# A change to a kernel

A Trainium2 kernel in Tile. Each change is traced through the code before it is run; then its result is given, and at the end why.

## The inputs

From the reference program:

~~~python
D_MODEL = 1024
BATCH = 1
SEQ = 2048
DEPTH = 1
D_MIX = D_MODEL
CONV_CH = D_MIX // 2
CONV_WIDTH = 31
FOX_HEADS = 8
FOX_HEAD_DIM = 64
FOX_WIDTH = FOX_HEADS * FOX_HEAD_DIM
Q_BLOCK = 128
N_MEM = 256
MEM_HEADS = 4
MEM_HEAD_DIM = 128
MEM_INNER = MEM_HEADS * MEM_HEAD_DIM
D_FF = 4 * D_MODEL
EPS = 1e-6
NEG_INF = -1e30
IN_COLS = 2 * CONV_CH + 3 * FOX_WIDTH + FOX_HEADS
kernel_name = "hymba_conformer_fox_sandwich_memory"
_drawn_inputs = setup_inputs
def setup_inputs(seed: int = 0) -> dict:
    key = jax.random.key(seed)
    ks = jax.random.split(key, 24)
    nrm = lambda k, shape, fan_in: jax.random.normal(k, shape, jnp.float32) * (fan_in ** -0.5)
    gain = lambda k, shape: 1.0 + 0.05 * jax.random.normal(k, shape, jnp.float32)
    small = lambda k, shape: 0.02 * jax.random.normal(k, shape, jnp.float32)
    L = DEPTH
    return {
        "x": jax.random.normal(ks[0], (BATCH, SEQ, D_MODEL), jnp.float32),
        "mem": jax.random.normal(ks[1], (BATCH, N_MEM, D_MODEL), jnp.float32),
        "norm_mix_pre": gain(ks[2], (L, D_MODEL)),
        "norm_mix_post": gain(ks[3], (L, D_MODEL)),
        "w_in": nrm(ks[4], (L, D_MODEL, IN_COLS), D_MODEL),
        "b_forget": jax.random.uniform(ks[5], (L, FOX_HEADS), jnp.float32, 1.0, 5.0),
        "conv_w": nrm(ks[6], (L, CONV_WIDTH, CONV_CH), CONV_WIDTH),
        "conv_b": small(ks[7], (L, CONV_CH)),
        "conv_ln_g": gain(ks[8], (L, CONV_CH)),
        "conv_ln_b": small(ks[9], (L, CONV_CH)),
        "w_out": nrm(ks[10], (L, D_MIX, D_MODEL), D_MIX),
        "norm_mem_pre": gain(ks[11], (L, D_MODEL)),
        "norm_mem_post": gain(ks[12], (L, D_MODEL)),
        "norm_memkv": gain(ks[13], (L, D_MODEL)),
        "w_mq": nrm(ks[14], (L, D_MODEL, MEM_INNER), D_MODEL),
        "w_mk": nrm(ks[15], (L, D_MODEL, MEM_INNER), D_MODEL),
        "w_mv": nrm(ks[16], (L, D_MODEL, MEM_INNER), D_MODEL),
        "w_mo": nrm(ks[17], (L, MEM_INNER, D_MODEL), MEM_INNER),
        "norm_mlp_pre": gain(ks[18], (L, D_MODEL)),
        "norm_mlp_post": gain(ks[19], (L, D_MODEL)),
        "w_up": nrm(ks[20], (L, D_MODEL, D_FF), D_MODEL),
        "w_down": nrm(ks[21], (L, D_FF, D_MODEL), D_FF),
    }
def setup_inputs(seed=0):
    import zlib
    import numpy as np
    out = dict(_drawn_inputs(seed))
    spreads = {}
    factors = {'conv_ln_b': 4.148}
    for name, (base, spread) in spreads.items():
        noise = np.random.default_rng([zlib.crc32(name.encode()), seed]).standard_normal(out[name].shape)
        drawn = base * np.exp(spread * noise) if base else spread * noise
        out[name] = __import__('jax').numpy.asarray(drawn.astype(out[name].dtype))
    for name, factor in factors.items():
        out[name] = (out[name] * factor).astype(out[name].dtype)
    return out
~~~

## The kernel

This version passes the check below. Parts that the changes do not touch are left out, as marked.

~~~python
from contextlib import ExitStack
import numpy as np
import concourse.bass as bass
import concourse.tile as tile
from concourse import mybir
from concourse._compat import with_exitstack
from concourse.masks import make_identity
F32 = mybir.dt.float32
F32R = mybir.dt.float32r
AF = mybir.ActivationFunctionType
ALU = mybir.AluOpType
AX = mybir.AxisListType
PSUM = bass.MemoryType.PSUM
DRAM = bass.MemoryType.DRAM
P = 128
S = 2048
D = 1024
KT = D // P
TC = 512
NCH = S // TC
HALF = 1024
NH = 8
DH = 64
CONV = 31
PAD = CONV - 1
CCH = 512
NMEM = 256
MH = 4
DFF = 4096
EPS = 1e-6
NEG = -1e30
QB = 256
BUFS = {
    "wr": 2, "wh": 2, "wl": 2, "xh": 1, "xl": 1,
    "mk": 6, "bk": 7, "vk": 1,
    "mu": 5, "bu": 2, "bp": 2,
    "ms": 4, "bs": 3, "vs": 3,
    "mm": 2, "sc": 2, "pt": 2, "o": 1, "stat": 1,
}
MAIN = dict(k="mk", u="mu", u2="mu", s="ms", ps="mm", tp="mm", pv="mm", w=("wh", "wl"))
SIDE = dict(k="bk", u="bu", u2="bp", s="bs", ps="sc", tp="pt", pv="o", w=("xh", "xl"))
class Trunk:
    def __init__(self, ctx, tc, ins, out):
        self.tc = tc
        self.nc = tc.nc
        self.i = ins
        self.out = out
        self.n = 0
        pool = lambda name, **kw: ctx.enter_context(tc.tile_pool(name=name, bufs=1, **kw))
        self.cpool = pool("const")
        self.sb = pool("sb")
        self.pp = pool("ps", space=PSUM)
        self.dr = pool("dr", space=DRAM)
    def _t(self, pool, shape, dt, tag, bufs, name):
        self.n += 1
        return pool.tile(shape, dt, name=f"{name}_{self.n}", tag=tag, bufs=bufs)
    def tile(self, tag, shape, dt=F32, name="t"):
        return self._t(self.sb, shape, dt, tag, BUFS[tag], name)
    def ps(self, tag, shape=(P, TC)):
        return self._t(self.pp, list(shape), F32, tag, BUFS[tag], tag)
    def st(self, shape, dt=F32, name="st"):
        return self._t(self.sb, shape, dt, "st", 16, name)
    def dram(self, shape, dt=F32, name="d"):
        self.n += 1
        return self.dr.tile(shape, dt, name=f"{name}_{self.n}", tag=f"{name}_{self.n}")
    def load(self, dst, src):
        self.nc.gpsimd.dma_start(dst, src)
    def store(self, dst, src):
        self.nc.sync.dma_start(dst, src)
    def add(self, out, a, b):
        self.nc.vector.tensor_tensor(out=out, in0=a, in1=b, op=ALU.add)
    def mul(self, out, a, b):
        self.nc.vector.tensor_tensor(out=out, in0=a, in1=b, op=ALU.mult)
    def split(self, hi, lo, x):
        self.nc.scalar.copy(hi, x)
        self.nc.vector.tensor_tensor(out=lo, in0=x, in1=hi.bitcast(F32), op=ALU.subtract)
    def scaled_split(self, hi, lo, x, s):
        self.nc.scalar.activation(hi, x, AF.Copy, scale=s)
        self.nc.vector.scalar_tensor_tensor(
            out=lo, in0=x, scalar=s, in1=hi.bitcast(F32), op0=ALU.mult, op1=ALU.subtract)
    def weight(self, src, shape, into=None, g=MAIN):
        raw = self.tile("wr", [P] + shape, F32, "wr")
        self.nc.sync.dma_start(raw, src)
        if into is None:
            hi, lo = [self.tile(t, [P] + shape, F32R, t) for t in g["w"]]
        else:
            hi, lo = into
        self.split(hi, lo, raw)
        return hi, lo
    def wtiles(self, src, g=MAIN):
        wh, wl = self.weight(src, [KT, P], g=g)
        return [(wh[:, k], wl[:, k]) for k in range(KT)]
    def mm3(self, ps, lhs, rhs, first=True, last=True):
        mm = self.nc.tensor.matmul
        n = len(lhs)
        for j, ((ah, al), (bh, bl)) in enumerate(zip(lhs, rhs)):
            mm(ps, ah, bh, start=first and j == 0, stop=False)
            mm(ps, ah, bl, start=False, stop=False)
            mm(ps, al, bh, start=False, stop=last and j == n - 1)
    def square_sum(self, ss, x, first, tag):
        if first:
            self.nc.scalar.activation(ss, x, AF.Square)
        else:
            sq = self.tile(tag, list(x.shape), name="sq")
            self.nc.scalar.activation(sq, x, AF.Square)
            self.add(ss, ss, sq)
    def token_mean(self, ss, ones, w=TC):
        ps = self.ps("stat")
        n = w // P
        for t in range(n):
            self.nc.tensor.matmul(ps[:, t : t + 1], ss[:, t * P : (t + 1) * P], ones[:, 0:1],
                                  start=True, stop=True)
        return ps[:, :n]
    def token_rstd(self, ss, ones, w=TC):
        m = self.token_mean(ss, ones, w)
        r = self.st([P, w // P], name="rstd")
        self.nc.scalar.activation(r, m, AF.Sqrt, bias=self.eps, scale=1.0)
        self.nc.vector.reciprocal(r, r)
        return r
    def spread(self, r, tag):
        n = r.shape[1]
        dg = self.tile(tag, [P, n, P], name="diag")
        self.mul(dg, self.ident.unsqueeze(1).to_broadcast([P, n, P]), r.unsqueeze(2).to_broadcast([P, n, P]))
        ps = self.ps("stat")
        self.nc.tensor.matmul(ps[:, : n * P], self.ones, dg.rearrange("p n q -> p (n q)"), start=True, stop=True)
        return ps[:, : n * P]
    @staticmethod
    def ktiles(hl):
        his, los = hl
        return [(his[k // 4][:, k % 4], los[k // 4][:, k % 4]) for k in range(KT)]
    def pair8(self, w, name, tags):
        ts = [self.tile(tag, [P, 4, w], F32R, name) for tag in tags]
        return ts[0::2], ts[1::2]
    def setup(self):
        nc, i = self.nc, self.i
        ct = lambda shape, name, dt=F32: self.cpool.tile(shape, dt, name=name)
        self.ident = ct([P, P], "ident")
        make_identity(nc, self.ident)
        self.ones = ct([P, P], "ones")
        nc.vector.memset(self.ones, 1.0)
        self.onesD = ct([P, 1], "onesD")
        nc.vector.memset(self.onesD, 1.0 / D)
        self.onesC = ct([P, P], "onesC")
        nc.vector.memset(self.onesC, 1.0 / CCH)
        self.eps = ct([P, 1], "eps")
        nc.vector.memset(self.eps, EPS)
        self.g = ct([P, 7, KT], "gains")
        self.cw = ct([P, 4, CONV], "convw")
        self.cvec = ct([P, 3, 4], "cvec")
        self.bf = ct([NH, 1], "bf")
        self.wf = ct([P, KT, 64], "wf", F32R)
        self.carry = ct([NH, 1], "carry")
        self.rs = {c: ct([P, NH, 4], f"rs{c}") for c in range(NCH)}
        self.d_u = [self.dram([P, PAD + S], name="du") for _ in range(4)]
        self.d_cu = [self.dram([P, 4, TC], name="dcu") for _ in range(NCH)]
        self.d_att = [[self.dram([P, TC], name="datt") for _ in range(NCH)] for _ in range(4)]
        self.d_k = [[self.dram([2, 2, DH, HALF], name="dk") for _ in range(2)] for _ in range(4)]
        self.d_q = [[self.dram([2, 2, DH, TC], name="dq") for _ in range(NCH)] for _ in range(4)]
        self.d_v = [self.dram([NH, P, 8, P], name="dv") for _ in range(2)]
        self.d_nc = [self.dram([NH, HALF], name="dnc") for _ in range(2)]
        self.d_rs = [self.dram([NH, TC], name="drs") for _ in range(NCH)]
        self.d_mk = self.dram([P, MH, 2, NMEM], name="dmk")
        self.d_mv = self.dram([P, 2, 2, MH * P], name="dmv")
        self.d_x1 = [self.dram([P, KT, TC], name="dx1") for _ in range(NCH)]
        self.d_x2 = [self.dram([P, KT, TC], name="dx2") for _ in range(NCH)]
    def setup_late(self):
        nc, i = self.nc, self.i
        self.load(self.cw, i["conv_w"])
        self.load(self.cvec, i["cvec"])
        self.load(self.bf, i["b_forget"])
        nc.vector.memset(self.wf.bitcast(F32), 0.0)
        raw = self.tile("vs", [P, KT, NH], name="wfraw")
        self.load(raw, i["w_f"])
        nc.scalar.copy(self.wf[:, :, 0:NH], raw)
        nc.vector.tensor_tensor(out=self.wf[:, :, 32 : 32 + NH], in0=raw,
                                in1=self.wf[:, :, 0:NH].bitcast(F32), op=ALU.subtract)
        z = self.st([P, PAD], name="zpad")
        nc.vector.memset(z, 0.0)
        for t in range(4):
            self.store(self.d_u[t][:, :PAD], z)
    def mem_load(self):
        m = [self.tile("bu", [P, 4, NMEM], name="mem") for _ in range(2)]
        for b in range(2):
            self.nc.sync.dma_start(m[b], self.i["mem"][4 * b : 4 * b + 4].rearrange("k p t -> p k t"))
        return m
    def x_load(self, c, dma, tag):
        xs = []
        for b in range(2):
            t = self.tile(tag, [P, 4, TC], name="x")
            dma(t, self.i["x"][4 * b : 4 * b + 4, :, c * TC : (c + 1) * TC].rearrange("k p t -> p k t"))
            xs.append(t)
        return xs
    def normed(self, out, xs, g, w, tags, stag="ms"):
        nc = self.nc
        ss = self.tile(stag, [P, w], name="nss")
        for k in range(KT):
            self.square_sum(ss, xs[k // 4][:, k % 4], k == 0, stag)
        yield 4
        r = self.spread(self.token_rstd(ss, self.onesD, w), stag)
        yield 1
        hl = self.pair8(w, "h", tags)
        for k in range(KT):
            x = xs[k // 4][:, k % 4]
            nc.vector.scalar_tensor_tensor(out=x, in0=x, scalar=g[:, k : k + 1], in1=r,
                                           op0=ALU.mult, op1=ALU.mult)
            if k % 2:
                sl = slice(k % 4 - 1, k % 4 + 1)
                self.split(hl[0][k // 4][:, sl], hl[1][k // 4][:, sl], xs[k // 4][:, sl])
                yield 2.4
        out.extend(self.ktiles(hl))
    def mem_stage(self, mt):
        nc, i = self.nc, self.i
        mk = self.tile("bk", [P, MH, 2, NMEM], F32R, name="mk")
# ... lines 214 to 220 left out
        mv = self.tile("bk", [P, 2, 2, MH * P], F32R, name="mv")
        pss = [self.ps("sc") for _ in range(2)]
# ... lines 223 to 232 left out
    def mix_in(self, h, ht, late=None):
# ... lines 234 to 239 left out
        for b in range(2):
            wv = []
            for q in range(2):
                wv.append([self.tile("mu", [P, 4, 256], F32R, name="wv") for _ in range(2)])
                self.weight(i["w_v"][b, q], [4, 256], wv[q])
            wk = [(wv[k // 4][0][:, k % 4], wv[k // 4][1][:, k % 4]) for k in range(KT)]
            for t in range(8):
# ... lines 247 to 249 left out
                v = self.tile("ms", [P, 4, 2, DH], F32R, name="v")
# ... lines 251 to 256 left out
    def glu(self, h, t, ht, late):
# ... lines 258 to 260 left out
        for j in range(2):
# ... lines 262 to 266 left out
            sig = self.tile("ms", [P, TC], name="sig")
# ... lines 268 to 284 left out
    def qk(self, h, t, ht):
        nc, i = self.nc, self.i
        for base in (12, 8):
            w = self.wtiles(i["w_in"][base + t])
            for j in range(2):
                ps = self.ps("mm")
                self.mm3(ps, w, ht[j])
                o = self.tile("mu", [P, 2, TC], F32R, name="qk")
# ... lines 293 to 298 left out
    def conv_push(self, c, t):
        nc = self.nc
        box = {}
        def begin():
            if t == 0:
                self.acc = self.tile("vk", [P, 4, TC], name="acc")
            box["u"] = u = self.tile("vs", [P, PAD + TC], name="cu")
            self.load(u, self.d_u[t][:, c * TC : (c + 1) * TC + PAD])
            nc.vector.tensor_scalar(
                out=self.acc[:, t], in0=u[:, 0:TC], scalar1=self.cw[:, t, 0:1],
                scalar2=self.cvec[:, 0, t : t + 1], op0=ALU.mult, op1=ALU.add)
        def tap(w):
            a = self.acc[:, t]
            nc.vector.scalar_tensor_tensor(
                out=a, in0=box["u"][:, w : w + TC], scalar=self.cw[:, t, w : w + 1], in1=a,
                op0=ALU.mult, op1=ALU.add)
# ... lines 315 to 319 left out
    def conv_norm(self, c):
        nc = self.nc
        acc = self.acc
        box = {}
        def mean():
            tot = self.tile("vs", [P, TC], name="tot")
            t2 = self.tile("vs", [P, TC], name="tot2")
            self.add(tot, acc[:, 0], acc[:, 1])
            self.add(t2, acc[:, 2], acc[:, 3])
            self.add(tot, tot, t2)
            box["mu"] = self.ps("stat")
            nc.tensor.matmul(box["mu"], self.onesC, tot, start=True, stop=True)
        def center(t):
            if t == 0:
                box["ss"] = self.tile("vs", [P, TC], name="lss")
            a = acc[:, t]
            nc.vector.tensor_tensor(out=a, in0=a, in1=box["mu"], op=ALU.subtract)
            self.square_sum(box["ss"], a, t == 0, "vs")
            if t == 3:
                box["r"] = self.token_rstd(box["ss"], self.onesC)
        def finish(t):
            if t == 0:
                box["r"] = self.spread(box["r"], "vs")
            a = acc[:, t]
            self.mul(a, a, box["r"])
            nc.scalar.activation(a, a, AF.Silu, bias=self.cvec[:, 2, t : t + 1],
                                 scale=self.cvec[:, 1, t : t + 1])
            if t == 3:
                self.store(self.d_cu[c], acc)
        self.bg.insert(0, (c, 1.8, mean))
        for t in range(4):
            self.bg.insert(1 + t, (c, 1.2, lambda t=t: center(t)))
        for t in range(4):
            self.bg.insert(5 + t, (c, 0.9, lambda t=t: finish(t)))
    def gate(self, h, ht):
        nc = self.nc
        W = HALF
        z, e, u, ln = [self.tile("mu", [NH, W], name="gate") for _ in range(4)]
# ... lines 358 to 369 left out
        nc.scalar.activation(e, e, AF.Exp, scale=-1.0)
# ... lines 371 to 384 left out
    def attend(self, chunks):
        nc = self.nc
        L = TC * (chunks[-1] + 1)
        small = L <= HALF
        pend = None
        for hd in range(NH):
            t, e = hd // 2, hd % 2
            if small:
                kv = self.tile("bk", [P, 2, L], F32R, name="kv")
                ks, v = kv[:, 0], kv[:, 1].rearrange("p (t d) -> p t d", d=P)
            else:
                ks = self.tile("bk", [P, L], F32R, name="ks")
                v = self.tile("bk", [P, L // P, P], F32R, name="vv")
            bias = self.tile("bk", [P, L], name="bias")
            for g in range((L + HALF - 1) // HALF):
                w = min(HALF, L - g * HALF)
                sl = slice(g * HALF, g * HALF + w)
                self.load(ks[:, sl], self.d_k[t][g][e, :, :, :w].rearrange("l d t -> (l d) t"))
                self.load(bias[:, sl], self.d_nc[g][hd : hd + 1, :w].to_broadcast([P, w]))
                self.load(v[:, 8 * g : 8 * g + w // P], self.d_v[g][hd, :, : w // P])
            for c in chunks:
                q = self.tile("bu", [P, 2, TC], F32R, name="q")
                for l in range(2):
                    for r in range(2):
                        self.load(q[r * DH : (r + 1) * DH, l], self.d_q[t][c][e, l])
                for b in range(TC // QB):
                    rows = []
                    sc = self.scores(c, hd, b, ks, bias, q, small, rows)
                    pv = self.values(*pend) if pend is not None else iter(())
                    for cost in sc:
                        yield cost
                        cost = next(sc, None)
                        if cost is not None:
                            yield cost
# ... lines 419 to 424 left out
        for c in chunks:
            flat = self.rs[c].rearrange("p a b -> p (a b)")
            nc.vector.reciprocal(flat, flat)
            ps = self.ps("stat")
            nc.tensor.transpose(ps[:32, :P], flat, self.ident)
            rt = self.tile("bs", [32, P], name="rt")
            nc.scalar.copy(rt, ps[:32, :P])
            self.store(self.d_rs[c].rearrange("a (b c) -> (a b) c", c=P), rt)
    def scores(self, c, hd, b, ks, bias, q, small, rows):
        nc = self.nc
        L = c * TC + (b + 1) * QB
        dg = self.tile("bs", [P, 2, QB], name="dg")
        nc.gpsimd.affine_select(
            out=dg, in_=bias[:, L - QB : L].unsqueeze(1).to_broadcast([P, 2, QB]),
            pattern=[[P, 2], [-1, QB]], compare_op=ALU.is_ge, fill=NEG, base=0, channel_multiplier=1)
        if small:
            pr = self.tile("bk", [P, 2, HALF], name="prow")
            rows += [pr[:, 0, :L], pr[:, 1, :L]]
        else:
            rows += [self.tile("bk", [P, L], name="prow") for _ in range(2)]
        mx = self.st([P, 2, 9], name="mx")
        for t in range(2):
            p = rows[t]
            qs = slice(b * QB + t * P, b * QB + (t + 1) * P)
            n = 0
            for k0 in range(0, L, TC):
                w = min(TC, L - k0)
                ps = self.ps("sc")
                nc.tensor.matmul(ps[:, :w], q[:, 0, qs], ks[:, k0 : k0 + w], start=True, stop=False)
                nc.tensor.matmul(ps[:, :w], q[:, 1, qs], ks[:, k0 : k0 + w], start=False, stop=True)
                d0 = max(L - QB, k0)
                parts = []
                if min(d0, k0 + w) > k0:
                    parts.append((k0, min(d0, k0 + w), bias[:, k0 : min(d0, k0 + w)]))
                if k0 + w == L:
                    parts.append((d0, L, dg[:, t]))
                for (a, z, bi) in parts:
                    nc.vector.tensor_tensor_reduce(
                        out=p[:, a:z], in0=ps[:, a - k0 : z - k0], in1=bi, op0=ALU.add, op1=ALU.max,
                        scale=1.0, scalar=-3e38, accum_out=mx[:, t, n : n + 1])
                    n += 1
                if k0 + w == L:
                    nm = mx[:, t, 8:9]
                    nc.vector.tensor_reduce(nm, mx[:, t, :n], axis=AX.X, op=ALU.max, negate=True)
                    nc.scalar.activation(p, p, AF.Exp, bias=nm, scale=1.0,
                                         accum_out=self.rs[c][:, hd, 2 * b + t : 2 * b + t + 1])
                yield 0.43 * w / TC
    def values(self, c, hd, b, prow, v):
        nc = self.nc
        L = c * TC + (b + 1) * QB
        e = hd % 2
        nk = L // P
        o = self.ps("o")[:, :QB]
        prev = None
        for k0 in range(0, nk + 2, 2):
            cur = None
            if k0 < nk:
# ... lines 482 to 486 left out
                pp = self.tile("bp", [P, 2, 2, QB], F32R, name="pp")
# ... lines 488 to 498 left out
        tmp = self.tile("bs", [P, QB], name="otmp")
        mine, other = slice(e * DH, (e + 1) * DH), slice((1 - e) * DH, (2 - e) * DH)
        nc.scalar.copy(tmp[mine], o[other])
        self.add(tmp[mine], o[mine], tmp[mine])
        self.store(self.d_att[hd // 2][c][mine, b * QB : (b + 1) * QB], tmp[mine])
    def take_y(self, ps, ys, f, g, ss, tag):
        self.nc.scalar.activation(ys[f // 4][:, f % 4], ps, AF.Copy, scale=g[:, f : f + 1])
        self.square_sum(ss, ps, f == 0, tag)
    def residual(self, g, ys, ss, xsrc, dst):
        r = self.token_rstd(ss, self.onesD)
        yield 1.5
        r = self.spread(r, g["s"])
        yield 1
        for k in range(KT):
            y = ys[k // 4][:, k % 4]
            x = self.tile(g["s"], [P, TC], name="xr")
            self.load(x, xsrc(k))
            self.mul(y, y, r)
            self.add(y, y, x)
            if k % 4 == 3:
                self.store(dst[:, k - 3 : k + 1], ys[k // 4])
            yield 1.2
    def mix_out(self, c, g):
        nc, i = self.nc, self.i
        hl = self.pair8(TC, "cat", [g["k"]] * 4)
        cu = self.tile(g["k"], [P, 4, TC], name="cu")
        self.load(cu, self.d_cu[c])
        self.split(hl[0][0], hl[1][0], cu)
        yield 2.2
        at = self.tile(g["k"], [P, 4, TC], name="at")
        for t in range(4):
            self.load(at[:, t], self.d_att[t][c])
            rb = self.tile(g["s"], [P, TC], name="rb")
            for e in range(2):
                self.load(rb[e * DH : (e + 1) * DH],
                          self.d_rs[c][2 * t + e : 2 * t + e + 1].to_broadcast([DH, TC]))
            self.mul(at[:, t], at[:, t], rb)
            if t % 2:
                sl = slice(t - 1, t + 1)
                self.split(hl[0][1][:, sl], hl[1][1][:, sl], at[:, sl])
                yield 2.4
        kt = self.ktiles(hl)
        ys = [self.tile(g["k"], [P, 4, TC], name="y") for _ in range(2)]
        ss = self.tile(g["s"], [P, TC], name="ss")
        for f in range(KT):
            w = self.wtiles(i["w_out"][f], g)
            ps = self.ps(g["ps"])
            self.mm3(ps, w, kt)
            self.take_y(ps, ys, f, self.g[:, 1], ss, g["s"])
            yield 5.2
        yield from self.residual(g, ys, ss, lambda k: i["x"][k, :, c * TC : (c + 1) * TC], self.d_x1[c])
        h2 = self.pair8(TC, "h2", [g["k"]] * 4)
        s2 = self.tile(g["s"], [P, TC], name="s2s")
        for k in range(KT):
            x = ys[k // 4][:, k % 4]
            self.scaled_split(h2[0][k // 4][:, k % 4], h2[1][k // 4][:, k % 4], x, self.g[:, 2, k : k + 1])
            self.square_sum(s2, x, k == 0, g["s"])
            yield 1.2
        sc = self.token_rstd(s2, self.onesD)
        nc.vector.tensor_scalar(out=sc, in0=sc, scalar1=float(P) ** -0.5, scalar2=None, op0=ALU.mult)
        yield from self.cross(c, h2, sc, g)
    def cross(self, c, h2, sc, g):
        nc, i = self.nc, self.i
        kt = self.ktiles(h2)
        q2 = [self.tile(g["k"], [P, 2, 2, TC], F32R, name="mq") for _ in range(2)]
        for f in range(MH):
            w = self.wtiles(i["w_mq"][f], g)
            ps = self.ps(g["ps"])
# ... lines 567 to 569 left out
        mk = self.tile(g["k"], [P, MH, 2, NMEM], F32R, name="mk2")
        self.load(mk, self.d_mk)
        mv = self.tile(g["k"], [P, 2, 2, MH * P], F32R, name="mv2")
        self.load(mv, self.d_mv)
        o2 = [self.tile(g["k"], [P, 2, 2, TC], F32R, name="mo") for _ in range(2)]
        os = []
        pend = None
        for hd in range(MH + 1):
            if hd < MH:
                q = q2[hd // 2][:, hd % 2]
                p = self.tile(g["u"], [P, 4, NMEM], name="mp")
                rsum = self.st([P, 4], name="rsum")
                for a in range(2):
                    ps = self.ps(g["ps"])
# ... lines 584 to 602 left out
            if pend is not None:
                pp, ph = pend
                pts = []
                for m in range(2):
# ... lines 607 to 609 left out
                    pt = self.tile(g["u2"], [P, 2, TC], F32R, name="mpt")
# ... lines 611 to 616 left out
                o = o2[ph // 2][:, ph % 2]
                self.split(o[:, 0], o[:, 1], ps)
                os.append((o[:, 0], o[:, 1]))
                yield 1.5
            if hd < MH:
                pend = (p, hd)
        ys = [self.tile(g["k"], [P, 4, TC], name="y2") for _ in range(2)]
        ss = self.tile(g["s"], [P, TC], name="ss2")
        for f2 in range(4):
            wh, wl = self.weight(i["w_mo"][f2], [2, MH, P], g=g)
            for e in range(2):
                f = 2 * f2 + e
                ps = self.ps(g["ps"])
                self.mm3(ps, [(wh[:, e, k], wl[:, e, k]) for k in range(MH)], os)
                self.take_y(ps, ys, f, self.g[:, 4], ss, g["s"])
                yield 2.6
        yield from self.residual(g, ys, ss, lambda k: self.d_x1[c][:, k], self.d_x2[c])
        self.x2[c] = ys
    def mlp_prep(self, c):
        nc = self.nc
        xs = self.x2.pop(c)
        hl = self.pair8(TC, "h3", ["mk"] * 4)
        ss = self.tile("ms", [P, TC], name="ss3")
        for k in range(KT):
            x = xs[k // 4][:, k % 4]
            self.scaled_split(hl[0][k // 4][:, k % 4], hl[1][k // 4][:, k % 4], x, self.g[:, 5, k : k + 1])
            self.square_sum(ss, x, k == 0, "ms")
            yield 1.3
        m = self.token_mean(ss, self.onesD)
        r4 = self.st([P, 4], name="r2")
        nc.vector.tensor_scalar(out=r4, in0=m, scalar1=EPS, scalar2=None, op0=ALU.add)
        nc.vector.reciprocal(r4, r4)
        self.h3[c] = (self.ktiles(hl), r4)
    def mlp(self, c, before=(), ahead=()):
        nc, i = self.nc, self.i
        before, ahead = iter(before), iter(ahead)
        ht, r4 = self.h3.pop(c)
        ys = [self.tile("mk", [P, 4, TC], name="yacc") for _ in range(2)]
        ssy = r2 = None
        def up(f):
            hid = self.tile("mu", [P, 2, TC], F32R, name="hid")
            w = self.wtiles(i["w_up"][f])
            ps = self.ps("mm")
            self.mm3(ps, w, ht)
            r = self.tile("ms", [P, TC], name="relu")
            nc.scalar.activation(r, ps, AF.Relu)
            self.mul(r, r, r)
            self.split(hid[:, 0], hid[:, 1], r)
            return hid[:, 0], hid[:, 1]
        nb = DFF // 512
        hids = []
        for f in range(5):
            hids.append(up(f))
            next(before, None)
            next(before, None)
            yield 5.2
        for _ in before:
            pass
        for blk in range(nb):
            cur, hids = hids[:4], hids[4:]
            if blk == nb - 1:
                r2 = self.tile("ms", [P, TC], name="r2b")
                nc.scalar.copy(r2, self.spread(r4, "ms"))
                ssy = self.tile("ms", [P, TC], name="ssy")
            for o2 in range(4):
                wh, wl = self.weight(i["w_down"][blk, o2], [2, 4, P])
                for e in range(2):
                    o = 2 * o2 + e
                    ps = self.ps("mm")
                    self.mm3(ps, [(wh[:, e, k], wl[:, e, k]) for k in range(4)], cur)
                    y = ys[o // 4][:, o % 4]
                    if blk == 0:
                        nc.scalar.copy(y, ps)
                    else:
                        self.add(y, ps, y)
                    if blk == nb - 1:
                        self.mul(y, y, r2)
                        self.square_sum(ssy, y, o == 0, "ms")
                if blk == nb - 1:
                    for _ in range(3):
                        next(ahead, None)
                yield 5.2
            for f in range(4 * blk + 5, min(4 * blk + 9, DFF // P)):
                hids.append(up(f))
                yield 5.2
        for _ in ahead:
            pass
        self.fin[c] = (ys, ssy)
    def mlp_out(self, c):
        nc = self.nc
        ys, ssy = self.fin.pop(c)
        r = self.spread(self.token_rstd(ssy, self.onesD), "ms")
        yield 1
        for f in range(KT):
            x2 = self.tile("ms", [P, TC], name="x2r")
            self.load(x2, self.d_x2[c][:, f])
            y = ys[f // 4][:, f % 4]
            nc.vector.scalar_tensor_tensor(out=y, in0=y, scalar=self.g[:, 6, f : f + 1], in1=r,
                                           op0=ALU.mult, op1=ALU.mult)
            self.add(y, y, x2)
            if f % 2:
                self.store(self.out[f - 1 : f + 1, :, c * TC : (c + 1) * TC].rearrange("k p t -> p k t"),
                           ys[f // 4][:, f % 4 - 1 : f % 4 + 1])
            yield 1
    def conv_flush(self, c):
        while self.bg and self.bg[0][0] <= c:
            self.bg.pop(0)[2]()
    def drive(self, main, side=(), ratio=1.0, bg=0.0, drain=True):
        side = iter(side)
        tm = ts = tb = 0.0
        for c in main:
            tm += c
            while ts < tm * ratio:
                s = next(side, None)
                if s is None:
                    break
                ts += s
            while self.bg and tb < (tm + ts) * bg:
                _, cost, fn = self.bg.pop(0)
                fn()
                tb += cost
        print("drive", round(tm), round(ts), len(self.bg))
        for s in side if drain else ():
            if s is None:
                break
            ts += s
            while self.bg and tb < (tm + ts) * bg:
                _, cost, fn = self.bg.pop(0)
                fn()
                tb += cost
        print("  drained", round(ts), len(self.bg))
    def run(self):
        nc = self.nc
        self.bg = []
        self.setup()
        self.h3, self.x2, self.fin = {}, {}, {}
        nc.sync.dma_start(self.g, self.i["gains"])
        xs = self.x_load(0, nc.sync.dma_start, "mk")
        mt, h = [], [[] for _ in range(NCH)]
        def chain(*gs):
            for g in gs:
                yield from g
        def norm(c, xs=None):
            if xs is None:
                xs = self.x_load(c, self.load, "bk")
            yield from self.normed(h[c], xs, self.g[:, 0], TC,
                                   ["mk"] * 4 if c % 2 == 0 else ["mk", "mk", "bk", "bk"])
        def mixer(c, g):
            self.conv_flush(c)
            yield from self.mix_out(c, g)
        def memory():
            m = self.mem_load()
            yield from self.normed(mt, m, self.g[:, 3], NMEM, ["mu"] * 4, "bs")
        self.drive(norm(0, xs))
        self.setup_late()
        n1 = norm(1)
        n2 = chain(norm(2), norm(3))
        self.drive(self.mix_in(0, h[:2], n1), bg=0.42)
        self.drive(memory())
        self.drive(self.mem_stage(mt), n2, ratio=1.0)
        self.drive(self.mix_in(1, h[2:]), self.attend([0, 1]), ratio=0.4, bg=0.3)
        done = set()
        def tail():
            yield from self.attend([2])
            for c in (1, 2, 3):
                if c > 1:
                    yield from self.attend([3]) if c == 2 else ()
                yield from mixer(c, SIDE)
                done.add(c)
                while c in self.x2:
                    yield None
        side = tail()
        def prep(c):
            while c not in done:
                next(side)
            yield from self.mlp_prep(c)
        self.drive(mixer(0, MAIN), side, ratio=0.3, bg=0.05, drain=False)
        self.drive(self.mlp_prep(0))
        self.drive(self.mlp(0, (), prep(1)), side, ratio=0.8, bg=0.2, drain=False)
        self.drive(self.mlp(1, self.mlp_out(0), prep(2)), side, ratio=0.98, bg=0.2, drain=False)
        self.drive(self.mlp(2, self.mlp_out(1), prep(3)), side, ratio=0.55, bg=0.2)
        self.drive(self.mlp(3, self.mlp_out(2)))
        self.drive(self.mlp_out(3))
@with_exitstack
def trunk_kernel(ctx: ExitStack, tc: tile.TileContext, *args):
    ins = dict(zip(_NAMES, args))
    Trunk(ctx, tc, ins, args[len(_NAMES)]).run()
_NAMES = ["x", "mem", "gains", "w_in", "w_v", "w_f", "b_forget", "conv_w", "cvec", "w_out",
          "w_mq", "w_mk", "w_mv", "w_mo", "w_up", "w_down"]
def _layout(a):
    tr = lambda w, *s: np.asarray(w)
    f = {n: np.asarray(v)[0] for n, v in a.items()}
    def cols(w):
        k, n = w.shape
        return w.reshape(k // P, P, n // P, P).transpose(2, 1, 0, 3)
    def vec(v):
        return v.reshape(-1, P).T
    L = {}
# ... lines 815 to 834 left out
def kernel(**inputs):
# ... lines 836 to 839 left out
    for name, a in _layout(inputs).items():
        arrays[f"in_{name}_dram"] = a
        args.append(nc.dram_tensor(f"in_{name}_dram", a.shape, mybir.dt.from_np(a.dtype), kind="ExternalInput").ap())
    args.append(nc.dram_tensor("out_0_dram", (KT, P, S), F32, kind="ExternalOutput").ap())
# ... lines 844 to 849 left out
~~~

## The check

Each version is built for the chip and then run in the instruction-level simulator with its race detector on. The run must end, and the outputs must be finite and agree with the reference within bounds. A version can fail by a data race, a semaphore race, a deadlock, NaN or inf, wrong values, a read of memory that it has not written, or a refusal by the build. The simulator fills memory that was never written with NaN and refuses most reads of bytes that still belong to an earlier tile. Tile gives a tile its slot at its first write; tiles of one tag take their slots in the order in which the code first writes them, while other ready work may be reordered; a deadlock over slots is found when the kernel is built. The race detector takes semaphore waits and drains, with what follows from them, as order. Queue order serves between TensorE's matmuls and transposes, except in the row-tile case below; on another engine it does not order a compute instruction's write after an earlier compute instruction's read, whatever the distance. It also counts as data races, when nothing orders them, two engines on one PSUM bank and 32-partition quadrant, reads included; two matmuls from different row tiles of one tiling mode into one bank and quadrant; and two Pool instructions in which different Q7 cores both read or both write the same 16 partitions, the cores being counted from each operand's start partition. A wait on an engine's compute instruction covers its earlier compute instructions. Most reads of SBUF or PSUM bytes last written under another tensor's name are refused, padding included.

## Change 1, to the kernel above

~~~diff
--- before.py
+++ after.py
@@ -34,11 +34,12 @@
     "wr": 2, "wh": 2, "wl": 2, "xh": 1, "xl": 1,
     "mk": 6, "bk": 7, "vk": 1,
     "mu": 5, "bu": 2, "bp": 2,
-    "ms": 4, "bs": 3, "vs": 3,
+    "ms": 4, "bs": 3, "vs": 3, "row": 3,
     "mm": 2, "sc": 2, "pt": 2, "o": 1, "stat": 1,
 }
 MAIN = dict(k="mk", u="mu", u2="mu", s="ms", ps="mm", tp="mm", pv="mm", w=("wh", "wl"))
 SIDE = dict(k="bk", u="bu", u2="bp", s="bs", ps="sc", tp="pt", pv="o", w=("xh", "xl"))
+LOG = lambda *a: None
 class Trunk:
     def __init__(self, ctx, tc, ins, out):
         self.tc = tc
@@ -104,25 +105,33 @@
             sq = self.tile(tag, list(x.shape), name="sq")
             self.nc.scalar.activation(sq, x, AF.Square)
             self.add(ss, ss, sq)
-    def token_mean(self, ss, ones, w=TC):
+    def token_rstd(self, ss, scale):
+        ps = self.ps("stat")
+        for t in range(4):
+            self.nc.tensor.matmul(ps[:, t : t + 1], ss[:, t * P : (t + 1) * P], self.sel[0][:, 0, 0:1],
+                                  start=True, stop=True)
+        r = self.st([P, 4], name="rstd")
+        self.nc.scalar.activation(r, ps[:, :4], AF.Sqrt, bias=self.eps, scale=1.0)
+        self.nc.vector.reciprocal(r, r)
+        return r
+    def row_mean(self, ss, sel, w=TC):
         ps = self.ps("stat")
         n = w // P
         for t in range(n):
-            self.nc.tensor.matmul(ps[:, t : t + 1], ss[:, t * P : (t + 1) * P], ones[:, 0:1],
-                                  start=True, stop=True)
-        return ps[:, :n]
-    def token_rstd(self, ss, ones, w=TC):
-        m = self.token_mean(ss, ones, w)
-        r = self.st([P, w // P], name="rstd")
-        self.nc.scalar.activation(r, m, AF.Sqrt, bias=self.eps, scale=1.0)
+            self.nc.tensor.matmul(ps[:n, :P], sel[:, t, :n], ss[:, t * P : (t + 1) * P],
+                                  start=t == 0, stop=t == n - 1)
+        return ps[:n, :P]
+    def row_rstd(self, ss, sel, w=TC):
+        r = self.tile("row", [4, P], name="row")[: w // P]
+        self.nc.scalar.activation(r, self.row_mean(ss, sel, w), AF.Sqrt, bias=self.eps[: w // P], scale=1.0)
         self.nc.vector.reciprocal(r, r)
         return r
-    def spread(self, r, tag):
-        n = r.shape[1]
-        dg = self.tile(tag, [P, n, P], name="diag")
-        self.mul(dg, self.ident.unsqueeze(1).to_broadcast([P, n, P]), r.unsqueeze(2).to_broadcast([P, n, P]))
+    def spread(self, r):
+        n = r.shape[0]
         ps = self.ps("stat")
-        self.nc.tensor.matmul(ps[:, : n * P], self.ones, dg.rearrange("p n q -> p (n q)"), start=True, stop=True)
+        for t in range(n):
+            self.nc.tensor.matmul(ps[:, t * P : (t + 1) * P], self.ident[:n, t : t + 1].to_broadcast([n, P]), r,
+                                  start=True, stop=True)
         return ps[:, : n * P]
     @staticmethod
     def ktiles(hl):
@@ -136,10 +145,15 @@
         ct = lambda shape, name, dt=F32: self.cpool.tile(shape, dt, name=name)
         self.ident = ct([P, P], "ident")
         make_identity(nc, self.ident)
-        self.ones = ct([P, P], "ones")
+        self.ones = ct([P, 1], "ones")
         nc.vector.memset(self.ones, 1.0)
-        self.onesD = ct([P, 1], "onesD")
-        nc.vector.memset(self.onesD, 1.0 / D)
+        self.sel = []
+        for n, v in (("selD", 1.0 / D), ("selC", 1.0 / CCH)):
+            t = ct([P, 4, 4], n)
+            nc.vector.memset(t, 0.0)
+            for j in range(4):
+                nc.vector.memset(t[:, j, j : j + 1], v)
+            self.sel.append(t)
         self.onesC = ct([P, P], "onesC")
         nc.vector.memset(self.onesC, 1.0 / CCH)
         self.eps = ct([P, 1], "eps")
@@ -153,7 +167,7 @@
         self.rs = {c: ct([P, NH, 4], f"rs{c}") for c in range(NCH)}
         self.d_u = [self.dram([P, PAD + S], name="du") for _ in range(4)]
         self.d_cu = [self.dram([P, 4, TC], name="dcu") for _ in range(NCH)]
-        self.d_att = [[self.dram([P, TC], name="datt") for _ in range(NCH)] for _ in range(4)]
+        self.d_att = [self.dram([4, P, TC], name="datt") for _ in range(NCH)]
         self.d_k = [[self.dram([2, 2, DH, HALF], name="dk") for _ in range(2)] for _ in range(4)]
         self.d_q = [[self.dram([2, 2, DH, TC], name="dq") for _ in range(NCH)] for _ in range(4)]
         self.d_v = [self.dram([NH, P, 8, P], name="dv") for _ in range(2)]
@@ -196,7 +210,7 @@
         for k in range(KT):
             self.square_sum(ss, xs[k // 4][:, k % 4], k == 0, stag)
         yield 4
-        r = self.spread(self.token_rstd(ss, self.onesD, w), stag)
+        r = self.spread(self.row_rstd(ss, self.sel[0], w))
         yield 1
         hl = self.pair8(w, "h", tags)
         for k in range(KT):
@@ -336,10 +350,10 @@
             nc.vector.tensor_tensor(out=a, in0=a, in1=box["mu"], op=ALU.subtract)
             self.square_sum(box["ss"], a, t == 0, "vs")
             if t == 3:
-                box["r"] = self.token_rstd(box["ss"], self.onesC)
+                box["r"] = self.row_rstd(box["ss"], self.sel[1])
         def finish(t):
             if t == 0:
-                box["r"] = self.spread(box["r"], "vs")
+                box["r"] = self.spread(box["r"])
             a = acc[:, t]
             self.mul(a, a, box["r"])
             nc.scalar.activation(a, a, AF.Silu, bias=self.cvec[:, 2, t : t + 1],
@@ -404,9 +418,8 @@
                 self.load(v[:, 8 * g : 8 * g + w // P], self.d_v[g][hd, :, : w // P])
             for c in chunks:
                 q = self.tile("bu", [P, 2, TC], F32R, name="q")
-                for l in range(2):
-                    for r in range(2):
-                        self.load(q[r * DH : (r + 1) * DH, l], self.d_q[t][c][e, l])
+                for r in range(2):
+                    self.load(q[r * DH : (r + 1) * DH], self.d_q[t][c][e].rearrange("l d t -> d l t"))
                 for b in range(TC // QB):
                     rows = []
                     sc = self.scores(c, hd, b, ks, bias, q, small, rows)
@@ -500,43 +513,39 @@
         mine, other = slice(e * DH, (e + 1) * DH), slice((1 - e) * DH, (2 - e) * DH)
         nc.scalar.copy(tmp[mine], o[other])
         self.add(tmp[mine], o[mine], tmp[mine])
-        self.store(self.d_att[hd // 2][c][mine, b * QB : (b + 1) * QB], tmp[mine])
+        self.store(self.d_att[c][hd // 2, mine, b * QB : (b + 1) * QB], tmp[mine])
     def take_y(self, ps, ys, f, g, ss, tag):
         self.nc.scalar.activation(ys[f // 4][:, f % 4], ps, AF.Copy, scale=g[:, f : f + 1])
         self.square_sum(ss, ps, f == 0, tag)
-    def residual(self, g, ys, ss, xsrc, dst):
-        r = self.token_rstd(ss, self.onesD)
+    def residual(self, ys, ss, xs, dst):
+        r = self.row_rstd(ss, self.sel[0])
         yield 1.5
-        r = self.spread(r, g["s"])
+        r = self.spread(r)
         yield 1
         for k in range(KT):
             y = ys[k // 4][:, k % 4]
-            x = self.tile(g["s"], [P, TC], name="xr")
-            self.load(x, xsrc(k))
             self.mul(y, y, r)
-            self.add(y, y, x)
+            self.add(y, y, xs[k // 4][:, k % 4])
             if k % 4 == 3:
                 self.store(dst[:, k - 3 : k + 1], ys[k // 4])
             yield 1.2
     def mix_out(self, c, g):
         nc, i = self.nc, self.i
-        hl = self.pair8(TC, "cat", [g["k"]] * 4)
         cu = self.tile(g["k"], [P, 4, TC], name="cu")
         self.load(cu, self.d_cu[c])
-        self.split(hl[0][0], hl[1][0], cu)
-        yield 2.2
         at = self.tile(g["k"], [P, 4, TC], name="at")
-        for t in range(4):
-            self.load(at[:, t], self.d_att[t][c])
-            rb = self.tile(g["s"], [P, TC], name="rb")
-            for e in range(2):
-                self.load(rb[e * DH : (e + 1) * DH],
-                          self.d_rs[c][2 * t + e : 2 * t + e + 1].to_broadcast([DH, TC]))
-            self.mul(at[:, t], at[:, t], rb)
-            if t % 2:
-                sl = slice(t - 1, t + 1)
-                self.split(hl[0][1][:, sl], hl[1][1][:, sl], at[:, sl])
-                yield 2.4
+        self.load(at, self.d_att[c].rearrange("t p n -> p t n"))
+        rb = self.tile(g["k"], [P, 4, TC], name="rb")
+        for e in range(2):
+            self.load(rb[e * DH : (e + 1) * DH],
+                      self.d_rs[c].rearrange("(t e) n -> e t n", e=2)[e : e + 1].to_broadcast([DH, 4, TC]))
+        yield 1
+        hl = self.pair8(TC, "cat", [g["k"]] * 4)
+        for b in range(2):
+            if b == 1:
+                self.mul(at, at, rb)
+            self.split(hl[0][b], hl[1][b], (cu, at)[b])
+            yield 2.3
         kt = self.ktiles(hl)
         ys = [self.tile(g["k"], [P, 4, TC], name="y") for _ in range(2)]
         ss = self.tile(g["s"], [P, TC], name="ss")
@@ -546,7 +555,8 @@
             self.mm3(ps, w, kt)
             self.take_y(ps, ys, f, self.g[:, 1], ss, g["s"])
             yield 5.2
-        yield from self.residual(g, ys, ss, lambda k: i["x"][k, :, c * TC : (c + 1) * TC], self.d_x1[c])
+        xs = self.x_load(c, self.load, g["k"])
+        yield from self.residual(ys, ss, xs, self.d_x1[c])
         h2 = self.pair8(TC, "h2", [g["k"]] * 4)
         s2 = self.tile(g["s"], [P, TC], name="s2s")
         for k in range(KT):
@@ -554,7 +564,7 @@
             self.scaled_split(h2[0][k // 4][:, k % 4], h2[1][k // 4][:, k % 4], x, self.g[:, 2, k : k + 1])
             self.square_sum(s2, x, k == 0, g["s"])
             yield 1.2
-        sc = self.token_rstd(s2, self.onesD)
+        sc = self.token_rstd(s2, self.sel[0])
         nc.vector.tensor_scalar(out=sc, in0=sc, scalar1=float(P) ** -0.5, scalar2=None, op0=ALU.mult)
         yield from self.cross(c, h2, sc, g)
     def cross(self, c, h2, sc, g):
@@ -622,6 +632,9 @@
                 pend = (p, hd)
         ys = [self.tile(g["k"], [P, 4, TC], name="y2") for _ in range(2)]
         ss = self.tile(g["s"], [P, TC], name="ss2")
+        xs = [self.tile(g["k"], [P, 4, TC], name="x1") for _ in range(2)]
+        for b in range(2):
+            self.load(xs[b], self.d_x1[c][:, 4 * b : 4 * b + 4])
         for f2 in range(4):
             wh, wl = self.weight(i["w_mo"][f2], [2, MH, P], g=g)
             for e in range(2):
@@ -630,7 +643,7 @@
                 self.mm3(ps, [(wh[:, e, k], wl[:, e, k]) for k in range(MH)], os)
                 self.take_y(ps, ys, f, self.g[:, 4], ss, g["s"])
                 yield 2.6
-        yield from self.residual(g, ys, ss, lambda k: self.d_x1[c][:, k], self.d_x2[c])
+        yield from self.residual(ys, ss, xs, self.d_x2[c])
         self.x2[c] = ys
     def mlp_prep(self, c):
         nc = self.nc
@@ -642,9 +655,8 @@
             self.scaled_split(hl[0][k // 4][:, k % 4], hl[1][k // 4][:, k % 4], x, self.g[:, 5, k : k + 1])
             self.square_sum(ss, x, k == 0, "ms")
             yield 1.3
-        m = self.token_mean(ss, self.onesD)
-        r4 = self.st([P, 4], name="r2")
-        nc.vector.tensor_scalar(out=r4, in0=m, scalar1=EPS, scalar2=None, op0=ALU.add)
+        r4 = self.tile("row", [4, P], name="r2")
+        nc.vector.tensor_scalar(out=r4, in0=self.row_mean(ss, self.sel[0]), scalar1=EPS, scalar2=None, op0=ALU.add)
         nc.vector.reciprocal(r4, r4)
         self.h3[c] = (self.ktiles(hl), r4)
     def mlp(self, c, before=(), ahead=()):
@@ -676,7 +688,7 @@
             cur, hids = hids[:4], hids[4:]
             if blk == nb - 1:
                 r2 = self.tile("ms", [P, TC], name="r2b")
-                nc.scalar.copy(r2, self.spread(r4, "ms"))
+                nc.scalar.copy(r2, self.spread(r4))
                 ssy = self.tile("ms", [P, TC], name="ssy")
             for o2 in range(4):
                 wh, wl = self.weight(i["w_down"][blk, o2], [2, 4, P])
@@ -705,15 +717,20 @@
     def mlp_out(self, c):
         nc = self.nc
         ys, ssy = self.fin.pop(c)
-        r = self.spread(self.token_rstd(ssy, self.onesD), "ms")
+        r = self.spread(self.row_rstd(ssy, self.sel[0]))
         yield 1
+        xs = []
+        def fetch(f):
+            xs.append(self.tile("ms", [P, TC], name="x2r"))
+            self.load(xs[f], self.d_x2[c][:, f])
+        fetch(0)
         for f in range(KT):
-            x2 = self.tile("ms", [P, TC], name="x2r")
-            self.load(x2, self.d_x2[c][:, f])
+            if f + 1 < KT:
+                fetch(f + 1)
             y = ys[f // 4][:, f % 4]
             nc.vector.scalar_tensor_tensor(out=y, in0=y, scalar=self.g[:, 6, f : f + 1], in1=r,
                                            op0=ALU.mult, op1=ALU.mult)
-            self.add(y, y, x2)
+            self.add(y, y, xs[f])
             if f % 2:
                 self.store(self.out[f - 1 : f + 1, :, c * TC : (c + 1) * TC].rearrange("k p t -> p k t"),
                            ys[f // 4][:, f % 4 - 1 : f % 4 + 1])
@@ -735,7 +752,7 @@
                 _, cost, fn = self.bg.pop(0)
                 fn()
                 tb += cost
-        print("drive", round(tm), round(ts), len(self.bg))
+        LOG("drive", round(tm), round(ts), len(self.bg))
         for s in side if drain else ():
             if s is None:
                 break
@@ -744,7 +761,7 @@
                 _, cost, fn = self.bg.pop(0)
                 fn()
                 tb += cost
-        print("  drained", round(ts), len(self.bg))
+        LOG("  drained", round(ts), len(self.bg))
     def run(self):
         nc = self.nc
         self.bg = []
@@ -790,7 +807,7 @@
             while c not in done:
                 next(side)
             yield from self.mlp_prep(c)
-        self.drive(mixer(0, MAIN), side, ratio=0.3, bg=0.05, drain=False)
+        self.drive(mixer(0, MAIN), side, ratio=0.6, bg=0.05, drain=False)
         self.drive(self.mlp_prep(0))
         self.drive(self.mlp(0, (), prep(1)), side, ratio=0.8, bg=0.2, drain=False)
         self.drive(self.mlp(1, self.mlp_out(0), prep(2)), side, ratio=0.98, bg=0.2, drain=False)
~~~

### Trace

1. The diff in order.
- `BUFS` gains `"row": 3`; `LOG` replaces the prints.
- `token_mean` goes. `token_rstd` reads `sel[0]`; `row_mean`, `row_rstd` and a new `spread` use tag `row` and PSUM tag `stat`.
- `ones` shrinks to [P, 1], `onesD` goes, and two [P, 4, 4] `sel` constants come.
- `d_att` becomes one [4, P, TC] DRAM tile per chunk.
- `normed`, `conv_norm`, `residual`, `mlp_prep`, `mlp` and `mlp_out` use the row form.
- `attend` loads `q` in two DMAs.
- `mix_out` loads `cu`, `at` and `rb` whole, in tag `k`, and `residual` receives preloaded `xs`.
- `cross` preloads x1 in tag `k`; `mlp_out` fetches x2 one tile ahead.
- The first side ratio goes from 0.3 to 0.6.

2. Is `row_mean` right? `sel[:, t, :n]` is 128 x n and holds the constant only in column t. The moving operand is `ss[:, t*P:(t+1)*P]`. Four accumulating matmuls into `ps[:n, :P]` give row t the mean of block t. The first has `start=t == 0`, which clears the bits of bank and quadrant as the Trainium skill states for PSUM, and the other three add. For `w=256`, n is 2 and only rows 0 and 1 are written and read. Both memsets of `sel` cover its bytes. The value holds.

3. Is the new `spread` right? Stationary `ident[:n, t:t+1]` broadcast to [n, 128] and moving `r` [n, 128] give `out[m, q] = r[t, q]` in columns t*128 onward. Each `start=True` clears bits, but no later matmul adds to earlier columns, so their data stays. All four start at partition 0, hence one row tile. Between `row_mean` and `spread` stands the ScalarE or VectorE read that fills `r`, so Tile orders the single `stat` bank.

4. Do the reshaped DMAs address the same data? `d_rs[c]` viewed as "(t e) n -> e t n", sliced at e, gives rows 2t+e, as before. `d_att[c]` as "t p n -> p t n" matches the store at `[hd // 2, mine, ...]`. The `q` load moves l to the second dimension on the DRAM side, while the SBUF side keeps its partitions in dim 0. Nothing is lost.

5. Does `mk` with 6 slots suffice for MAIN? First writes come as cu, at, rb, hi0, lo0: five. hi1 takes the sixth, and lo1 gets the slot of cu or rb, both finished by then. `y` needs two more: four halves plus two is six. `xs` follows the last matmul on the halves, then h2 (4) with `ys` (2) is six once `xs` is read. In `cross`, q2, mk2, mv2 and mo make six; x1 (2), mo (2) and y2 (2) make six after q2, mk2 and mv2 end. SIDE has seven. No cycle appears here.

6. Can `row` with 3 slots lock against the single `stat` bank? A row lives across yields in `residual` (1.5), in `conv_norm` between `center(3)` and `finish(0)`, and in `r4` until the last block. During mixer(0) there can be MAIN, SIDE and conv: three. During mlp(0) there can be r4, SIDE and conv: three. At the last block r4(0) is spread before prep(1) makes the next. For mlp(1), `mlp_out(0)` comes while the side begins with attend([3]), with no residual row open. For mlp(2), the side is inside mixer(3), whose flush has finished conv. Three slots cover these.

7. Is the `mlp_out` prefetch safe in `ms` (4)? At most x2r f and f+1 are open beside the relu of `up`. `ssy` ends at `row_mean`, before the first fetch. Three of four.

8. Does SBUF still fit? The large tags, each at its largest printed tile:
- wr, wh, wl: 3 x 2 x 4096 = 24576.
- xh, xl: 8192.
- mk 6 x 8192 = 49152; bk 7 x 8192 = 57344; vk 8192.
- mu 5 x 4096 = 20480; bu 8192; bp 8192.
- ms 4 x 2048 = 8192; bs 3 x 2048 = 6144.

These sum to 198656 bytes per partition. `vs` holds `[P, PAD + TC]`, 542 x 4 = 2168, thrice: 6504. `st` has 16 slots and its largest tile is `zpad` [P, 30], 120 bytes: 1920. That gives 207080.

9. Constants before the change: ident, ones and onesC 1536; onesD, eps, bf and carry 16; gains 224; convw 496; cvec 48; wf 2048; four rs 512. That is 4880, for a total of 211960.
The Trainium skill gives 224 KiB active less 16 KiB of DMA scratch, about 208 KiB, which is 212992. The earlier version fits, with 1032 bytes over.

10. After the change: `row` adds 3 x 512 = 1536, although only four partitions are used, since a tile reserves its bytes on all 128. `sel` adds 128, `ones` gives back 508 and `onesD` 4. Net +1152: 213112, which is 120 bytes above 212992.
With slots rounded to 32 bytes the earlier total is `vs` 6528, `st` 2048, constants 5024 and 198656, or 212256, which still fits. The change then adds 1536 + 128 - 480 - 32 = 1152, making 213408, over by 416.

11. Does another tag shrink to pay for this? The removed diag tiles were 2048 bytes in `ms`, `bs` and `vs`. `ms` still has [P, TC] tiles, `bs` still has `dg` [P, 2, 256], and `vs` still has `cu`. The slot size is the largest of the tag, so nothing is returned. `st` keeps `zpad`. Left-out lines could only enlarge a tag.

12. Remaining places: the left-out lines of `gate` and others may use `ones`; they are not judged. `eps[: w // P]` is [n, 1] and matches the n output rows. The x1 load reads `d_x1`, which `residual` has stored and Tile orders.

13. Values, ordering and slots close. The space sum does not: by either rounding the version before fits below 208 KiB and the version after exceeds it by a few hundred bytes. This would be met at build, before any run. The reserve is that the limit is stated as approximate. The forecast is a refusal for lack of SBUF space.

Verdict before the run: the build refuses it (chance of passing: 21 in 100).

### Result

The version was refused by the build.

~~~text
ValueError: Not enough space for pool "sb" with 203.875 kb per partition, max_allocated=0 in MemoryType.SB. There was 203.3125 kb per partition left
  Pool allocated at kernel.py:50
  line 862, in kernel: trunk_kernel(tc, *args)
~~~

## Trying a fix

Steps 10 and 13 found this: pool "sb" wants 203.875 kb, the rounded 208768 bytes with 1536 for `row`, against 203.3125 left, 576 bytes short. Cutting `st` from 16 to 11 slots of 128 bytes frees 640; all three `row` slots stay.

~~~diff
--- before.py
+++ after.py
@@ -61,5 +61,5 @@
         return self._t(self.pp, list(shape), F32, tag, BUFS[tag], tag)
     def st(self, shape, dt=F32, name="st"):
-        return self._t(self.sb, shape, dt, "st", 16, name)
+        return self._t(self.sb, shape, dt, "st", 11, name)
     def dram(self, shape, dt=F32, name="d"):
         self.n += 1
~~~

Pool "sb" falls to 208128 bytes, 203.25 kb, which leaves 64 bytes below the printed 203.3125. The new risk is a slot cycle in `st`: printed code holds two `sc`, two `rsum` and one or two `mx` together, and left-out softmax lines likely add a few, still within 11. Other faults of change 1, in DMA views or `row` and `stat` slots, may have been hidden by the refusal. Chance of passing: 77 in 100.

The patched version deadlocked.

~~~text
DeadlockException: Deadlock detected!
Tile y_3162_18099 (needed by I-18270, InstActivation from kernel.py::518) is waiting for a slot of tag 'bk' of pool 'sb' (bufs=7); all of that tag's slots are held by cat_3157_18089, cat_3158_18090, cat_3159_18091, cat_3160_18092, y2_2971_16968, y2_2972_16969, y_3161_18098.
Tile xh_3199_18346 (needed by I-18348, InstTensorCopy from kernel.py::76) is waiting for a slot of tag 'xh' of pool 'sb' (bufs=1); all of that tag's slots are held by xh_3194_18311.
Tile sc_3196_18315 (needed by I-18316, InstMatmult from kernel.py::98) is waiting for a slot of tag 'sc' of pool 'ps' (bufs=2); all of that tag's slots are held by sc_3186_18245, sc_3191_18280.
Tile wr_3228_18501 (needed by I-18502, InstDMACopy from kernel.py::84) is waiting for a slot of tag 'wr' of pool 'sb' (bufs=2); all of that tag's slots are held by wr_3198_18344, wr_3224_18468.
[cut]
~~~

### A second try, on top of the first

The space fault is gone; a slot cycle that it hid shows. The first line of the message gives tag `bk`, 7 slots: four `cat`, two `y2` and one `y`, while the second `y` waits in `take_y`. `mlp_prep` pops `x2[c]` at its start but reads those `y2` over eight yields. The pop opens the guard `while c in self.x2`, and `drive` then repays the side's whole deficit in the next mixer. Its second `y` comes before the remaining `y2` reads: 4 + 2 + 2 is 8. Tile numbers suggest chunks 2 and 3. The ratio 0.6 and the shorter first yields of `mix_out` likely made the side wait earlier and owe more. The guard must hold until the last read, so the entry is deleted there; this also covers `attend([3])`.

~~~diff
--- before.py
+++ after.py
@@ -648,5 +648,5 @@
     def mlp_prep(self, c):
         nc = self.nc
-        xs = self.x2.pop(c)
+        xs = self.x2[c]
         hl = self.pair8(TC, "h3", ["mk"] * 4)
         ss = self.tile("ms", [P, TC], name="ss3")
@@ -660,4 +660,5 @@
         nc.vector.reciprocal(r4, r4)
         self.h3[c] = (self.ktiles(hl), r4)
+        del self.x2[c]
     def mlp(self, c, before=(), ahead=()):
         nc, i = self.nc, self.i
~~~

Every read of `y2` now precedes the next mixer's or `attend([3])`'s tiles, so a mixer meets `bk` with at most four `cat`, two `y` and no older pair. `mlp` exhausts `ahead`, so the guard always opens. The space total stays at 203.25 kb. Remaining risks are a second cycle in the cut part, through `stat`, `row` or the 11 `st` slots, and change 1's DMA views, which have not yet run. Chance of passing: 72 in 100.

The patched version passed the check.

The run confirms that 203.25 kb fits, that 11 `st` slots suffice and that the later release ends the cycle; the patched version was not run on a chip. The patch cures both faults and keeps all of change 1. It gives up `st` slots and, in the order of the code, any interleaving of `mlp_prep` with the side's next stage; bounding the catch-up in `drive` is another place. "at most four `cat`, two `y`" is false: `cu`, `at` and `rb` share `bk` too. The part played by the ratio went untested.

## Why change 1 failed

A pool reserves, for each tag, `bufs` times its largest padded tile. Before the change the printed counts left `sb` 576 bytes free; its net growth, 1536 in the pool less 384 in the constants, is 1152. The `diag` tiles returned nothing, since larger or equal tiles set those tags' slots.

The second rule concerns the order of the code. Tiles of one tag are first written in code order, and a first write waits until a slot is free. If the last read of a tile held across yields comes in the code after work that needs its slot, the order is safe only where that read does not itself wait, directly or through other tags, on the blocked work. The lines that tie the late `y2` reads to the blocked work are not in the printed part of the message. Deleting the `x2` entry at the start of `mlp_prep` announced a release that had not happened, and `drive` may then emit in one step all the side work that the ratio still owes. Before the change only the pacing of the generators kept the reads early enough; no printed guard did. Which line upset that pacing was not tested singly. Holding the entry until `mlp_prep` has finished makes the guard mean what it says.

On a chip. The build refuses this version, so no program exists and nothing reaches a chip.

The trace in hindsight. The forecast was right. Steps 8 to 11 decided it: slot sizes, the growth, and the absence of a returned slot. Step 9 sums constants and slots without padding and gives "1032 bytes over", where 576 were free. Step 10 misses the size of the shortage: "120 bytes above 212992" and then "over by 416", where the message gives 576. Its padded `sb` sum is exact, so the missing 160 bytes lie in the space left: 212992 less printed constants of 4640 would leave 208352, not 208192. No printed line accounts for them. The first run settles the doubt in step 13 about the approximate limit.

The deadlock refutes "No cycle appears here" in step 5 and "slots" in the first sentence of step 13: step 5 passed SIDE with "SIDE has seven" and did not count the `y2` pair that waits for `mlp_prep`. Step 6 assumed an interleaving for `row`; three slots held in the patched version. Step 12 left `ones` in unseen lines open, and the patched version passes with it at [P, 1].

To carry over. When a change adds a pool tag with several slots to a nearly full SBUF pool, add up padded slot sizes times `bufs`, count nothing returned unless a tag's largest tile shrinks, its `bufs` is cut or the tag goes, and treat the page's approximate limit as uncertain by at least the 160 bytes that were missing here. Where generators are interleaved, also count the tiles that an earlier stage still holds, and where a guard is meant to cover them, open it only after their last read.
